# A change to a kernel

A Trainium2 kernel in Tile. Each change is traced through the code before it is run; then its result is given, and at the end why.

## The inputs

From the reference program:

~~~python
D_MODEL = 1024
BATCH = 1
SEQ = 1024
DEPTH = 1
CHUNK = 64
SUB = 16
N_SUB = CHUNK // SUB
EPS = 1e-6
A_HEADS = 8
A_DK = 128
A_KEY = A_HEADS * A_DK
A_DV = D_MODEL // A_HEADS
B_HEADS = 4
B_KEY = D_MODEL // 2
B_DK = B_KEY // B_HEADS
B_DV = D_MODEL // B_HEADS
B_RANK = 16
B_GATE_NORM = 16.0
C_HEADS = 8
C_DK = 128
C_KEY = C_HEADS * C_DK
C_DV = D_MODEL // C_HEADS
C_CONV = 4
C_QKV = 2 * C_KEY + D_MODEL
D_FF = 4 * D_MODEL
N_BRANCH = 3
SPLITS = (A_KEY, A_KEY, D_MODEL, D_MODEL,
          B_KEY, B_KEY, D_MODEL, B_RANK, D_MODEL,
          C_QKV, C_HEADS, C_HEADS, D_MODEL,
          N_BRANCH * D_MODEL)
N_IN = 2 * A_KEY + 2 * D_MODEL + 2 * B_KEY + 2 * D_MODEL + B_RANK + C_QKV + 2 * C_HEADS + D_MODEL + N_BRANCH * D_MODEL
_first_inputs = first_inputs
_narrow_inputs = first_inputs
D_MIX = D_MODEL
HEAD_DIM = 64
A_WIDTH = 3 * D_MIX // 8
A_HEADS_2 = A_WIDTH // HEAD_DIM
A_BLOCK = 128
B_WIDTH = 3 * D_MIX // 8
B_HEADS_2 = B_WIDTH // HEAD_DIM
def setup_inputs(seed=0):
    out = dict(first_inputs(seed))
    for name, value in second_inputs(seed + 1).items():
        if name != "x":
            out[name + "_2"] = value
    return out
def setup_inputs(seed=0):
    import zlib
    import numpy as np
    out = dict(_drawn_inputs(seed))
    spreads = {}
    factors = {'norm_mix_g_2': 8.0,
     'a_v_norm_g_2': 8.0,
     'a_spatial_w_2': 2.679,
     'a_spatial_b_2': 8.0,
     'b_conv_b_2': 8.0,
     'b_rg_w_2': 8.0,
     'b_rg_b_2': 64.0,
     'b_ig_w_2': 7.202,
     'b_ig_b_2': 64.0,
     'b_lambda_2': 4.785,
     'c_a_re_2': 64.0,
     'c_a_im_2': 39.048,
     'c_log_dt_2': 6.667,
     'c_b_re_2': 58.112,
     'c_b_im_2': 59.992,
     'c_c_re_2': 57.696,
     'c_c_im_2': 60.248,
     'c_glu_w_2': 7.092,
     'c_glu_b_2': 8.0,
     'mix_out_norm_g_2': 8.0,
     'norm_ffn_g_2': 8.0,
     'router_group_w_2': 4.708,
     'router_group_b_2': 8.0,
     'router_expert_w_2': 5.799,
     'router_expert_b_2': 64.0,
     'expert_w_gate_2': 4.708,
     'expert_w_up_2': 4.353,
     'expert_w_down_2': 4.366,
     'final_norm_g_2': 8.364}
    for name, (base, spread) in spreads.items():
        noise = np.random.default_rng([zlib.crc32(name.encode()), seed]).standard_normal(out[name].shape)
        drawn = base * np.exp(spread * noise) if base else spread * noise
        out[name] = jnp.asarray(drawn.astype(out[name].dtype))
    for name, factor in factors.items():
        out[name] = (out[name] * factor).astype(out[name].dtype)
    return out
~~~

## The kernel

This version passes the check below. Parts that the changes do not touch are left out, as marked.

~~~python
import math
from contextlib import ExitStack
import concourse.bass as bass
import concourse.tile as tile
from concourse import mybir
from concourse._compat import with_exitstack
import concourse._compat as _compat
def _quiet(msg, *args, **kwargs):
    pass
_compat.warn_once_per_call_stack = _quiet
_compat.log.warn_once_per_call_stack = _quiet
F32 = mybir.dt.float32
F32R = mybir.dt.float32r
I32 = mybir.dt.int32
U32 = mybir.dt.uint32
AF = mybir.ActivationFunctionType
OP = mybir.AluOpType
AX = mybir.AxisListType
PSUM = bass.MemoryType.PSUM
DRAM = bass.MemoryType.DRAM
PE = mybir.EngineType.PE
T = 1024
D = 1024
NT = 8
EPS = 1e-6
PASSES = ((0, 0), (0, 1), (1, 0))
def bcast_rows(ap, n, parts=128):
    return bass.AP(tensor=ap.tensor, offset=ap.offset, ap=[[0, parts], [1, n]])
class Kern:
    PRI, PRC = 4000, 8000
# ... lines 31 to 37 stand in the diff
        s.cst = ctx.enter_context(tc.tile_pool(name="cst", bufs=1))
        s.dr = ctx.enter_context(tc.tile_pool(name="dr", bufs=1, space=DRAM))
        s.pp = ctx.enter_context(tc.tile_pool(name="pp", bufs=1, space=PSUM))
        s.consts()
    def emit(s, name, ap, view=None):
        if name in s.dbg:
            d = s.dbg[name]
            s.nc.sync.dma_start(view(d) if view else d, ap)
    def pool(s, name, side=None):
        return s.tc.tile_pool(name=name, bufs=1, side=side, reuse_waits="tile")
    def mm(s, out, a, b, start=True, stop=True, **kw):
        n, m = math.prod(b.shape[1:]), math.prod(a.shape[1:])
        s.clk += (max(n, 2 * m) if b.dtype == F32R else 4 * max(n, m)) / 2400.0
        return s.nc.tensor.matmul(out, a, b, start=start, stop=stop, **kw)
    def tr(s, out, a, ident):
        s.clk += 0.107
        return s.nc.tensor.transpose(out, a, ident)
    def psd(s):
        return s.pp.tile([128, 512], F32, name="pd", tag="pd", bufs=4)
    def psl(s):
        return s.pp.tile([128, 512], F32, name="pl", tag="pl", bufs=2)
    def pss(s):
        return s.pp.tile([128, 512], F32, name="ps", tag="ps", bufs=1)
    def pst(s):
        return s.pp.tile([128, 512], F32, name="pt", tag="pt", bufs=1)
    def consts(s):
        nc, cst = s.nc, s.cst
        with s.pool("cw") as w:
            fi = w.tile([128, 128], I32, name="fi")
            nc.gpsimd.iota(fi, pattern=[[1, 128]], base=0, channel_multiplier=0)
            pi = w.tile([128, 128], I32, name="pi")
            nc.gpsimd.iota(pi, pattern=[[0, 128]], base=0, channel_multiplier=1)
            xo = w.tile([128, 128], I32, name="xo")
            nc.vector.tensor_tensor(xo, fi, pi, op=OP.bitwise_xor)
            xf = w.tile([128, 128], F32, name="xf")
            nc.vector.tensor_copy(xf, xo)
            df = w.tile([128, 128], I32, name="df")
            nc.gpsimd.iota(df, pattern=[[1, 128]], base=0, channel_multiplier=-1)
            dff = w.tile([128, 128], F32, name="dff")
            nc.vector.tensor_copy(dff, df)
            s.ident = cst.tile([128, 128], F32, name="ident")
            nc.vector.tensor_scalar(s.ident, dff, 0.0, None, op0=OP.is_equal)
            s.ge = cst.tile([128, 128], F32, name="ge")
            nc.vector.tensor_scalar(s.ge, dff, 0.0, None, op0=OP.is_ge)
            s.mneg = cst.tile([128, 128], F32, name="mneg")
            nc.vector.tensor_scalar(s.mneg, s.ge, 1.0, 1e30, op0=OP.subtract, op1=OP.mult)
            s.ones = cst.tile([128, 128], F32, name="ones")
            nc.vector.memset(s.ones, 1.0)
            s.gt = gt = cst.tile([128, 128], F32, name="gt")
            nc.vector.tensor_scalar(gt, dff, 0.0, None, op0=OP.is_gt)
            s.lev = {}
            for h in (1, 2, 4, 8, 16):
# ... lines 90 to 100 left out
    def split(s, dst, src, n):
        s.nc.scalar.copy(dst[:, 0], src)
        s.nc.vector.tensor_sub(dst[:, 1], src, dst[:, 0].bitcast(F32))
    def piece(s, parts, k, at=None):
        wp, tag, bufs = at or (s.wp, "wh", 3)
        raw = s.wp.tile([128, 512], F32, name="wr", tag="wr", bufs=2)
        off = 0
        for ap in parts:
            n = ap.shape[2]
            s.nc.sync.dma_start(raw.rearrange("p (k n) -> p k n", k=k)[:, :, off:off + n], ap)
            off += n
        w = wp.tile([128, 2, 512], F32R, name="wh", tag=tag, bufs=bufs)
        rv = raw.rearrange("p (k n) -> p k n", k=k)[:, :, :off]
# ... lines 114 to 121 left out
    def run(s, gen):
        for _ in gen:
            pass
    def g_dense_ch(s, hT, W, evac, ths=(0, 1), ns=(0, 1)):
        acc = {}
        for kp in range(4):
            for n in ns:
                for th in ths:
# ... lines 130 to 132 left out
                    for k in range(2):
                        for i, (a, b) in enumerate(PASSES):
# ... lines 135 to 142 left out
    def g_dense_tok(s, hT, W, evac, tps=range(4)):
        acc = {}
        for kp in range(4):
            for tp in tps:
# ... lines 147 to 149 left out
                for j in range(2):
                    t = 2 * tp + j
                    for k in range(2):
                        for i, (a, b) in enumerate(PASSES):
# ... lines 154 to 169 left out
    def drive(s, blocks, queues):
        cur, state = None, [None] * len(queues)
        while True:
            best, moved = None, False
            for n, q in enumerate(queues):
# ... lines 175 to 195 left out
            if cur is None:
                for i, (ok, fn) in enumerate(blocks[:s.AHEAD]):
                    if ok is None or ok():
                        cur = fn()
                        blocks.pop(i)
# ... lines 201 to 204 left out
            elif best is not None:
                s.clk = best
            else:
                assert not blocks and not any(state), "stuck"
                return
    def to_T(s, src, dst, t4):
        nc = s.nc
        for g in range(2):
            pt = s.psl()
            for k in range(4):
                nc.tensor.transpose(pt[:, k * 128:(k + 1) * 128],
                                    src[:, (4 * g + k) * 128:(4 * g + k + 1) * 128], s.ident)
# ... lines 217 to 221 left out
    def sumsq(s, pool, src, out1, n=1024):
        j = pool.tile([128, 1024], F32, name="sqj", tag="sqj", bufs=1)
        s.nc.scalar.activation(j[:, :n], src, AF.Square, accum_out=out1)
    def phase0(s, hT, wk):
        nc, A = s.nc, s.A
        g = wk.tile([128, D], F32, name="gain0", tag="gain", bufs=1)
        nc.scalar.dma_start(g, bcast_rows(A["ln_mix_pre"], D))
        x = A["x"][0].rearrange("(t p) d -> t p d", p=128)
        for t in range(NT):
            xt = wk.tile([128, D], F32, name="xt", bufs=3)
# ... lines 232 to 235 left out
            s.rsqrt(r, ss, 1.0 / D, EPS, 1)
            h = wk.tile([128, D], F32, name="h0", bufs=2)
# ... lines 238 to 242 left out
    def phase1(s):
        nc, tc, A = s.nc, s.tc, s.A
        O = s.OFF
        w_in = A["w_in"][0]
        yT_d = s.dr.tile([D, T], F32, name="yT_d")
        with ExitStack() as es:
            hp = es.enter_context(s.pool("hT1"))
# ... lines 250 to 253 left out
            s.wc = es.enter_context(s.pool("wc"))
            wk = es.enter_context(s.pool("wk"))
# ... lines 256 to 264 left out
    def units(s, hT, w_in, yT_d):
# ... lines 266 to 270 left out
        on = s.on
        def ready(tag, n):
            return lambda: free[tag] >= n
        def flush(j):
            if {("A", 2 * j), ("A", 2 * j + 1), ("B", j), ("C", 2 * j), ("C", 2 * j + 1)} <= flag:
                QF.append(s.flush_y(j, yT_d))
        def gate(key, tag, off_g, off_m, onorm):
# ... lines 278 to 282 left out
            return ready(tag, 1), fn
        s.Gs = {}
        blocks = []
        for j in range(4):
            for hh in range(2):
                h = 2 * j + hh
                P = dict(h=h, j=j, hh=hh)
                def cqk(P=P, h=h):
# ... lines 291 to 293 left out
                    QC.append(s.chain_c(P, flush))
# ... lines 295 to 299 left out
                def aqf(h=h, j=j, hh=hh):
                    free["ia"] -= 3
                    qkf = yield from s.branch_a(hT, w_in, h)
                    QA.append(s.gla(qkf, ("A", h), j, hh * 128, 128, hh * 128, 0.5, True, flush))
# ... lines 304 to 307 left out
                blocks += [(ready("ic", 2), cqk), (ready("ic", 1), cv)]
                if hh == 0:
                    blocks.append((ready("V", 1), v))
                blocks += [(ready("ia", 3), aqf),
                           gate(("GA", h), "G", O["a_g"] + h * 128, O["m"] + h * 128, on["hgrn_onorm"]),
                           gate(("GC", h), "Gc", O["c_g"] + h * 128, O["m"] + 2048 + h * 128,
                                on["gdn_onorm"])]
            def bqk(j=j):
                free["ia"] -= 3
                qkf = yield from s.branch_b(hT, w_in, j)
                QA.append(s.gla(qkf, ("B", j), j, 0, 256, 0, 128.0 ** -0.5, False, flush))
            blocks.append((lambda: free["ia"] >= 3 and "small1" in flag, bqk))
            for e in range(2):
                blocks.append(gate(("GB", j, e), "G", O["b_g"] + j * 256 + e * 128,
                                   O["m"] + 1024 + j * 256 + e * 128,
                                   on["gla_onorm"][:, e * 128:(e + 1) * 128]))
            blocks.append((ready("V", 1), lambda v=v, j=j: v(j, O["b_v"], "VB")))
        s.drive(blocks, [QC, QF, QA])
    def params1(s):
        nc, A, cst = s.nc, s.A, s.cst
# ... lines 328 to 345 left out
        s.on = {}
# ... lines 347 to 355 left out
    def small1(s, hT, w_in):
        nc, A, cst, wk = s.nc, s.A, s.cst, s.wk
        O = s.OFF
        raw = s.wc.tile([128, 8, 32], F32, name="wsr", tag="be", bufs=1)
        v = w_in.rearrange("(k p) n -> p k n", p=128)
        nc.scalar.dma_start(raw[:, :, 0:16], v[:, :, O["b_gk"]:O["b_gk"] + 16])
        nc.scalar.dma_start(raw[:, :, 16:32], v[:, :, O["c_a"]:O["c_a"] + 16])
        ws = s.wc.tile([128, 2, 256], F32R, name="wss", tag="br", bufs=1)
        s.split(ws, raw.rearrange("p k n -> p (k n)"), 256)
        sm = s.wc.tile([32, T], F32, name="sm", tag="E", bufs=1)
        for th in range(2):
            ps = s.psl()
            for k in range(8):
                for i, (a, b) in enumerate(PASSES):
# ... lines 370 to 377 left out
        for h in range(4):
            f = s.wc.tile([128, T], F32, name="fb", tag="raw", bufs=s.B_RAW)
# ... lines 380 to 440 left out
        rw = s.wc.tile([64, 256], F32, name="rw", tag="oc", bufs=1)
        nc.vector.tensor_copy(rw, pr[:64, :256])
        for i in range(2):
            nc.scalar.dma_start(s.rows[i], rw[:, i * 128:(i + 1) * 128])
        s.flag.add("small1")
        yield 4.0
    def gates(s, hT, w_in, off_g, off_m, onorm, tag="G", bufs=2):
# ... lines 448 to 451 left out
        def ev(tp, ps):
            t = wk.tile([128, 2, 256], F32, name="tg", tag="te", bufs=s.B_TE)
# ... lines 454 to 461 left out
    def finish(s, y, po, cs, dv, G, gc, rho, osc, first):
# ... lines 463 to 480 left out
        for i, c in enumerate(cs):
# ... lines 482 to 489 left out
    def gla(s, qkf, key, j, vc, dv, gc, osc, first, flush):
# ... lines 491 to 505 left out
        while h <= 64:
# ... lines 507 to 518 left out
            elif h == 32:
# ... lines 520 to 601 left out
    def branch_a(s, hT, w_in, h):
# ... lines 603 to 607 left out
        def ev(n, th, ps):
            x = slice(th * 512, (th + 1) * 512)
            t = wk.tile([128, 512], F32, name="ta", tag="te", bufs=s.B_TE)
# ... lines 611 to 631 left out
    def flush_y(s, j, yT_d):
# ... lines 633 to 635 left out
        for n in range(2):
            for g in range(2):
# ... lines 638 to 640 left out
                o = wk.tile([128, 512], F32, name="yo", tag="te", bufs=s.B_TE)
# ... lines 642 to 646 left out
    def conv_silu(s, R, ci, role):
        nc, wk = s.nc, s.wk
        acc = s.wc.tile([128, T], F32, name=f"cv_{role}", tag="ic", bufs=4)
        nc.scalar.activation(acc, R, AF.Copy, scale=s.cw[:, 3, ci:ci + 1])
        for i in range(1, 4):
            nc.vector.scalar_tensor_tensor(acc[:, i:], R[:, :T - i], s.cw[:, 3 - i, ci:ci + 1],
                                           acc[:, i:], op0=OP.mult, op1=OP.add)
        for th in range(2):
            x = slice(th * 512, (th + 1) * 512)
            t = wk.tile([128, 512], F32, name="ct", tag="te", bufs=s.B_TE)
# ... lines 657 to 659 left out
    def conv_block(s, hT, W, cis):
        nc, wk = s.nc, s.wk
        outs = []
        R = {}
        def ev(n, th, ps):
            if th == 0:
                R[n] = s.wc.tile([128, T], F32, name="raw", tag="raw", bufs=s.B_RAW)
            nc.scalar.copy(R[n][:, th * 512:(th + 1) * 512], ps)
            if th == 1:
                outs.append(s.conv_silu(R[n], cis[n], n))
        yield from s.g_dense_ch(hT, W, ev, ns=range(len(cis)))
        return outs
    def tok_ss(s, src, keep, ss):
        nc, wk = s.nc, s.wk
        for g in range(2):
            pt = s.pst()
            for c in range(4):
                s.tr(pt[:, c * 128:(c + 1) * 128], src[:, (4 * g + c) * 128:(4 * g + c + 1) * 128], s.ident)
# ... lines 678 to 692 left out
        be = s.wc.tile([128, 8, 128], F32, name="be", tag="be", bufs=1)
# ... lines 694 to 735 left out
        P.update(Kt=Kt, kT=kT, N=be, Q=E)
# ... lines 737 to 766 left out
    def inverse(s, P):
# ... lines 768 to 808 left out
        lo, up = slice(0, 64), slice(64, 128)
        ps = s.pst()
        for c in range(8):
            s.mm(ps[up, c * 64:(c + 1) * 64], N[lo, c, up], X[lo, c, lo],
                 tile_position=(0, 64))
        nc.vector.tensor_copy(Tm[up], ps[up].rearrange("p (c i) -> p c i", c=8))
        yield s.W_T
        ps = s.pst()
        for c in range(8):
            s.mm(ps[lo, c * 64:(c + 1) * 64], Tm[up, c], Y[up, c, up],
                 tile_position=(64, 0))
        nc.scalar.mul(Y[lo, :, up], ps[lo].rearrange("p (c i) -> p c i", c=8), -1.0)
        yield s.W_T
    def chain_c(s, P, flush):
# ... lines 823 to 830 left out
        while True:
# ... lines 832 to 884 left out
    def gain(s, pool, name):
        g = pool.tile([128, D], F32, name="gain", tag="gain", bufs=2)
        s.nc.scalar.dma_start(g, bcast_rows(s.A[name], D))
        return g
    def residual(s, pool, row, x_src, x_dst, gpost, gnext, hT, t, hr=2):
        nc = s.nc
        xt = pool.tile([128, D], F32, name="xr", tag="xr", bufs=2)
        nc.sync.dma_start(xt, x_src.rearrange("(t p) d -> t p d", p=128)[t])
        h = pool.tile([128, D], F32, name="hr", tag="hr", bufs=hr)
# ... lines 894 to 896 left out
        s.rsqrt(st[:, 1:2], st[:, 0:1], 1.0 / D, EPS, 1)
# ... lines 898 to 900 left out
        s.rsqrt(st[:, 3:4], st[:, 2:3], 1.0 / D, EPS, 1)
        nc.vector.scalar_tensor_tensor(h, xt, st[:, 3:4], gnext, op0=OP.mult, op1=OP.mult)
        s.to_T(h, hT[t // 4], t % 4)
    def phase2(s, hp, yT_d, x1_d):
        nc, tc, A = s.nc, s.tc, s.A
# ... lines 906 to 908 left out
        with s.pool("pw") as pw, s.pool("p2") as pl:
            yT = [hp.tile([128, 2, 8, 512], F32R, name="yT", tag="hT", bufs=2) for _ in range(2)]
            W = []
            for k in range(8):
                for kw in {0: (0, 1, 2, 3), 4: (4, 5, 6, 7)}.get(k, ()):
                    W.append([s.piece([w[:, kw:kw + 1, nh * 512:(nh + 1) * 512]], 1,
                                      (pw, "wo", 14) if kw < 7 else (pl, "wo", 2)) for nh in range(2)])
# ... lines 916 to 922 left out
            for t in range(8):
                o1 = pl.tile([128, D], F32, name="o1", tag="o1", bufs=3)
                ps = [s.psd(), s.psd()]
                for k in range(8):
                    for nh in range(2):
                        for i, (a, b) in enumerate(PASSES):
                            nc.tensor.matmul(ps[nh], yT[t // 4][:, a, k, (t % 4) * 128:(t % 4) * 128 + 128],
                                             W[k][nh][:, b, 0], start=(k == 0 and i == 0),
                                             stop=(k == 7 and i == 2))
                for nh in range(2):
                    nc.scalar.copy(o1[:, nh * 512:(nh + 1) * 512], ps[nh])
# ... lines 934 to 937 left out
    def phase3(s, hp, hT, x1_d, x2_d):
        nc, tc, A = s.nc, s.tc, s.A
        up, down = A["w_up"][0], A["w_down"][0]
        dv = down.rearrange("(f p) n -> p f n", p=128)
        hN = [None, None]
        with s.pool("p3") as pl:
            acc = pl.tile([128, 8, D], F32, name="acc")
            ups = {}
            def expand(fb):
                U = ups[fb] = {}
                def ev(n, th, ps):
                    if th == 0:
                        U[n] = pl.tile([128, 2, T], F32R, name="uT", tag="uT", bufs=s.LATE * 2)
# ... lines 951 to 956 left out
                s.dense_ch(hT, s.wcols(up, (fb * 256, 256)), ev)
            def contract(fbs, P, t, nh):
# ... lines 959 to 966 left out
                o = acc[:, t, nh * 512:(nh + 1) * 512]
# ... lines 968 to 972 left out
            def rows(fb, nh, at=None):
                return [s.piece([dv[:, 2 * fb + k:2 * fb + k + 1, nh * 512:(nh + 1) * 512]], 1, at)
                        for k in range(2)]
            for fb in range(16 - s.LATE):
                expand(fb)
                for nh in range(2):
                    P = rows(fb, nh)
                    for t in range(8):
                        contract([fb], [P], t, nh)
# ... lines 982 to 984 left out
            late = list(range(16 - s.LATE, 16))
            for fb in late:
                expand(fb)
            with s.pool("p3b") as pb:
                gp = s.gain(pb, "ln_mlp_post")
                gn = s.gain(pb, "norm_mix_g_2")
                P = [[rows(fb, nh, (pb, "wd", 4 * s.LATE - 2) if nh == 0 or fb < 15 else None)
                      for fb in late] for nh in range(2)]
                for t in range(8):
                    for nh in range(2):
                        contract(late, P[nh], t, nh)
# ... lines 996 to 1007 left out
    def s5_tables(s, pl):
        nc, A, cst = s.nc, s.A, s.cst
        V = nc.vector
        src = pl.tile([8, 3, 2, 64], F32, name="s5src")
        for i, n in enumerate(("c_a_re_2", "c_a_im_2")):
            nc.scalar.dma_start(src[:, i], A[n][0].rearrange("(g q) p -> q g p", g=2))
        ldt = pl.tile([8, 2], F32, name="ldt")
        nc.scalar.dma_start(ldt, A["c_log_dt_2"][0].rearrange("(g q) -> q g", g=2))
        V.tensor_copy(src[:, 2], ldt[:, :, None].to_broadcast([8, 2, 64]))
        pt = s.pst()
        for i in range(3):
            nc.tensor.transpose(pt[:, i * 8:(i + 1) * 8], src[:, i].rearrange("q g p -> q (g p)"),
# ... lines 1020 to 1022 left out
        are, aim, dt = k[:, 0], k[:, 1], k[:, 2]
# ... lines 1024 to 1042 left out
        P = pl.tile([128, 2, 9, 8], F32, name="s5P")
# ... lines 1044 to 1070 left out
        for i, n in enumerate(("c_b_re_2", "c_b_im_2")):
# ... lines 1072 to 1078 left out
        for i, n in enumerate(("c_c_re_2", "c_c_im_2")):
# ... lines 1080 to 1114 left out
        for g4 in range(4):
            ps = s.psl()
            for gi in range(4):
                g = g4 * 4 + gi
                gg, q = divmod(g, 8)
# ... lines 1120 to 1148 left out
        while n < 128:
# ... lines 1150 to 1156 left out
    def phase4(s, hp, hT, x2_d, x3_d, hn_d):
        nc, tc, A = s.nc, s.tc, s.A
        pl = s.p4
# ... lines 1160 to 1165 left out
        def load_cols(name, n, k=1):
            t = pl.tile([128, k, n], F32, name=name.replace("_2", "p"))
            for i in range(k):
                src = A[name][0] if k == 1 else A[name][0][i]
                nc.scalar.dma_start(t[:, i], src.rearrange("(m p) -> p m", p=128))
# ... lines 1171 to 1198 left out
        for i, n in enumerate(("b_rg_w_2", "b_ig_w_2")):
# ... lines 1200 to 1202 left out
        cx = [t4("cx") for _ in range(2)]
# ... lines 1204 to 1223 left out
        hs.append(s.rglru(pl, t4, bx[2], 2, cw, cb, rgb, igb, m4, gw))
        s.dense_ch(hT, s.wcols(w, (1280, 256)), ev_b(4))
        for m in range(3):
            nc.vector.tensor_mul(hs[m], hs[m], bg[m])
            yB.append(hs[m])
# ... lines 1229 to 1246 left out
        bs = pl.tile([128, 3, 128], F32, name="spb")
        for e in range(2):
            src = A["a_spatial_b_2"][0]
            nc.scalar.dma_start(bs[e * 64:(e + 1) * 64],
                                bass.AP(tensor=src.tensor, offset=src.offset + e * 128,
# ... lines 1252 to 1256 left out
        vt = [t4("vt").rearrange("p (b d) -> p b d", b=8) for _ in range(3)]
# ... lines 1258 to 1270 left out
        for m in range(3):
            u = uv[3 + m]
            for g in range(2):
# ... lines 1274 to 1280 left out
                nc.vector.tensor_add(t, ps.rearrange("p (b i) -> p b i", b=4),
                                     bs[:, m:m + 1].to_broadcast([128, 4, 128]))
                uu = u[:, g * 512:(g + 1) * 512]
                nc.vector.tensor_mul(uu, uu, t.rearrange("p b i -> p (b i)"))
            yA.append(u)
        return s.project(hp, t4, e9, yA, yB, yC, x2_d, x3_d, hn_d)
# ... lines 1287 to 1314 left out
    def s5_front(s, pl, t4, e, cx):
# ... lines 1316 to 1324 left out
        src = cxp_d.rearrange("g (q c) s n -> s c (g q) n", c=16)
        for st in range(8):
            nc.scalar.dma_start(X[(7 - st) * 16:(8 - st) * 16], src[st])
# ... lines 1328 to 1343 left out
        R = t4("s5R").rearrange("p (q n) -> p q n", q=8)
        V.tensor_copy(R, s.r8[:, :, None].to_broadcast([128, 8, 128]))
        nc.gpsimd.memset(R[:, :, 0:1], 0.0)
        Rf = R.rearrange("p q n -> p (q n)")
# ... lines 1348 to 1357 left out
        for i in range(2):
# ... lines 1359 to 1366 left out
            S.append(ov)
        def back(dcol, glb):
# ... lines 1369 to 1375 left out
            y_d = s.dr.tile([8, 16, 16, 128], F32, name="s5y_d")
            for g4 in range(4):
                ps = s.psl()
                for gi in range(4):
                    g = g4 * 4 + gi
                    gg, q = divmod(g, 8)
# ... lines 1382 to 1390 left out
                nc.scalar.dma_start(y_d.rearrange("s c g n -> (s c) g n")[:, g4 * 4:g4 * 4 + 4], yo)
# ... lines 1392 to 1394 left out
            for g in range(2):
                yc = t4("s5yc")
                ycv = yc.rearrange("p (s n) -> p s n", s=8)
                for q in range(8):
                    nc.scalar.dma_start(ycv[q * 16:(q + 1) * 16],
                                        y_d.rearrange("s c g n -> g c s n")[g * 8 + q])
# ... lines 1401 to 1404 left out
                yg.append(yc)
            out = []
            for n in range(2):
# ... lines 1408 to 1421 left out
                out.append(y)
            return out
        return back
    def project(s, hp, t4, e9, yA, yB, yC, x2_d, x3_d, hn_d):
        nc, tc, A, pl = s.nc, s.tc, s.A, s.p4
# ... lines 1427 to 1439 left out
        yT = [hp.tile([128, 2, 8, 512], F32R, name="y2T", tag="hT", bufs=2) for _ in range(2)]
        xv = x2_d.rearrange("(t p) d -> t p d", p=128)
        o1 = []
        def normed(Y, k0, scale, mul):
            acc = t4("ysq")
            for i, y in enumerate(Y):
# ... lines 1446 to 1457 left out
            for k, y in enumerate(Y, k0):
# ... lines 1459 to 1470 left out
        def partial(ks, r):
            for cb in range(4):
                x = slice(cb * 256, (cb + 1) * 256)
                acc = [s.psd() for _ in range(4)]
                for kk in (ks[:2], ks[2:]):
# ... lines 1476 to 1478 left out
                    for t in range(8):
                        o = acc[t // 2][:, t % 2 * 256:(t % 2 + 1) * 256]
                        for n, k in enumerate(kk):
                            for i, (a, b) in enumerate(PASSES):
# ... lines 1483 to 1489 left out
        for t in range(8):
            o1.append(t4("o1"))
            nc.sync.dma_start(o1[t], xv[t])
# ... lines 1493 to 1495 left out
        PA = [e9("pA", F32R).rearrange("p a b c -> p (a b c)")[:, :2048]
              .rearrange("p (n a c) -> p n a c", n=2, a=2) for _ in range(3)]
        for k in range(3):
            for nh in range(2):
                raw = s.wp.tile([128, 512], F32, name="wr", tag="wr", bufs=2)
                nc.sync.dma_start(raw, w[:, k, nh * 512:(nh + 1) * 512])
                s.split(PA[k][:, nh], raw, 512)
        gn = t4("gn")
        nc.scalar.dma_start(gn, bcast_rows(A["norm_ffn_g_2"], D))
        for t in range(8):
            x = o1[t]
            for nh in range(2):
                ps = s.psd()
                for k in range(3):
                    for i, (a, b) in enumerate(PASSES):
                        nc.tensor.matmul(ps, lhs(t, a, k), PA[k][:, nh, b],
                                         start=(k == 0 and i == 0), stop=(k == 2 and i == 2))
                add(x[:, nh * 512:(nh + 1) * 512], ps, rA, t)
            nc.sync.dma_start(x3_d.rearrange("(t p) d -> t p d", p=128)[t], x)
# ... lines 1515 to 1517 left out
            s.rsqrt(st[:, 1:2], st[:, 0:1], 1.0 / D, EPS, 1)
            V.scalar_tensor_tensor(h, x, st[:, 1:2], gn, op0=OP.mult, op1=OP.mult)
            nc.sync.dma_start(hn_d.rearrange("(t p) d -> t p d", p=128)[t], h)
# ... lines 1521 to 1532 left out
    def route(s, pl, lg):
# ... lines 1534 to 1575 left out
        s.gate = tl("gate", 2, 8, pl=s.mo)
# ... lines 1577 to 1579 left out
        V.tensor_scalar(m1, p, 1.0, None, op0=OP.add)
        V.reciprocal(m1, m1)
        V.tensor_mul(s.gate[:, 0], m1, gw)
        V.tensor_mul(s.gate[:, 1], s.gate[:, 0], p)
        OH = tl("OH", 2, 8, 16)
        for i, o in enumerate((o1, o2)):
            V.tensor_mul(OH[:, i].rearrange("p t (g e) -> p t g e", g=4),
                         ohg[:, :, :, None].to_broadcast([128, 8, 4, 4]),
                         o[:, :, None, :].to_broadcast([128, 8, 4, 4]))
        M = tl("M", 8, 16)
        V.tensor_add(M, OH[:, 0], OH[:, 1])
        C = tl("C", 9, 16)
        V.memset(C[:, 0], 0.0)
        for t in range(8):
            V.tensor_add(C[:, t + 1], C[:, t], M[:, t])
        ps = s.pss()
        nc.tensor.matmul(ps[:, 0:128], s.gt, M.rearrange("p t e -> p (t e)"), start=True, stop=False)
        nc.tensor.matmul(ps[:, 0:128], s.ones, C[:, :8].rearrange("p t e -> p (t e)"), start=False,
                         stop=True)
        pc = s.pst()
        nc.tensor.matmul(pc[:, 0:16], s.ones, C[:, 8], start=True, stop=True)
        s.cnt = tl("cnt", 16, dt=I32, pl=s.mo)
        V.tensor_copy(s.cnt, pc[:, 0:16])
        rk = tl("rk2", 8, 16)
        V.scalar_tensor_tensor(rk, io.to_broadcast([128, 8, 16]), 1024.0,
                               ps[:, 0:128].rearrange("p (t e) -> p t e", t=8), op0=OP.mult, op1=OP.add)
        dq = tl("dq", 2, 8, dt=I32)
        df = tl("destf", 2, 8)
        for i in range(2):
            V.tensor_mul(pr, OH[:, i], rk)
            V.tensor_reduce(df[:, i], pr, axis=AX.X, op=OP.add)
        V.tensor_copy(dq, df)
        di = tl("di", 2, 2, 8, dt=I32)
        V.tensor_scalar(di[:, 0], dq, 127, None, op0=OP.bitwise_and)
        V.tensor_scalar(di[:, 1], dq, 7, None, op0=OP.logical_shift_right)
        dc = tl("dc", 2, 2, 8)
        V.tensor_copy(dc, di)
        for i in range(2):
            HP = tl(f"HP{i}", 8, 128)
            HQ = tl(f"HQ{i}", 8, 128)
            i128 = s.iof[:, None, :].to_broadcast([128, 8, 128])
            V.tensor_tensor(HP, i128, dc[:, 0, i, :, None].to_broadcast([128, 8, 128]), op=OP.is_equal)
            V.tensor_tensor(HQ, i128, dc[:, 1, i, :, None].to_broadcast([128, 8, 128]), op=OP.is_equal)
            V.tensor_mul(HQ, HQ, s.tokf[:, i, :, None].to_broadcast([128, 8, 128]))
            for t in range(8):
                nc.tensor.matmul(pc[:, 128:256], HP[:, t], HQ[:, t], start=(i == 0 and t == 0),
                                 stop=(i == 1 and t == 7), skip_group_check=True)
        e0 = tl("e0", 128)
        V.tensor_scalar(e0, pc[:, 128:256], 0.0, s.dump, op0=OP.is_equal, op1=OP.mult)
        V.scalar_tensor_tensor(e0, pc[:, 128:256], -1.0, e0, op0=OP.add, op1=OP.add)
        s.ir = s.mo.tile([128, 128], I32, name="ir")
# ... lines 1631 to 1656 stand in the diff
            def gather(e, b, tag, bufs, when=None):
                x = pl.tile([128, D], F32, name="xg", tag=tag, bufs=bufs)
                if when is None:
                    fetch(e, b, x)
                else:
                    with tc.If(when):
                        fetch(e, b, x)
                return x
            def fetch(e, b, x):
                nc.gpsimd.indirect_dma_start(
                    out=x, out_offset=None, in_=hn_d,
                    in_offset=bass.IndirectOffsetOnAxis(ap=s.ia[:, 8 * e + b:8 * e + b + 1], axis=0))
            def turn(x, xT):
                for g in range(2):
                    pt = s.psl()
                    for k in range(4):
                        nc.tensor.transpose(pt[:, k * 128:(k + 1) * 128],
                                            x[:, (4 * g + k) * 128:(4 * g + k + 1) * 128], s.ident)
                    pv = pt.rearrange("p (k t) -> p k t", k=4)
# ... lines 1676 to 1688 stand in the diff
                def piece(i):
                    if i < len(pre):
# ... lines 1691 to 1697 stand in the diff
                    for kp in range(4):
                        for w in range(2):
                            pc = piece(8 * fh + 2 * kp + w)
                            for b in range(nb):
                                for k in range(2):
                                    for i, (x, y) in enumerate(PASSES):
                                        nc.tensor.matmul(
                                            P[b][w][:, f], xTs[b][:, x, 2 * kp + k], pc[:, y, k],
                                            start=(fh == 0 and kp == 0 and k == 0 and i == 0),
# ... lines 1707 to 1713 stand in the diff
                        pt = s.psl()
                        for k in range(2):
                            nc.tensor.transpose(pt[:, k * 128:(k + 1) * 128], t[:, k * 128:(k + 1) * 128],
                                                s.ident)
                        pv = pt[:, :256].rearrange("p (k t) -> p k t", k=2)
                        hi = hT[b][:, 0, 2 * fh:2 * fh + 2]
                        nc.scalar.copy(hi, pv)
                        V.tensor_sub(hT[b][:, 1, 2 * fh:2 * fh + 2], pv, hi.bitcast(F32))
                Q = [[s.psd(), s.psd()] for _ in range(nb)]
                for k in range(4):
                    for nh in range(2):
                        pc = piece(16 + 2 * k + nh)
                        for b in range(nb):
                            for i, (x, y) in enumerate(PASSES):
                                nc.tensor.matmul(Q[b][nh], hT[b][:, x, k], pc[:, y, 0],
                                                 start=(k == 0 and i == 0), stop=(k == 3 and i == 2))
                    if k == 1:
                        tail()
                for b in range(nb):
                    yo = pl.tile([128, D], F32, name="yo2", tag="yo2", bufs=2)
                    nc.scalar.copy(yo[:, :512], Q[b][0])
                    V.tensor_copy(yo[:, 512:], Q[b][1])
                    o = e * 8 + blocks[b]
                    nc.gpsimd.indirect_dma_start(
                        out=y_d, out_offset=bass.IndirectOffsetOnAxis(ap=s.ir[:, o:o + 1], axis=0),
                        in_=yo, in_offset=None)
# ... lines 1740 to 1805 stand in the diff
                    nc.sync.dma_start(y, y_d[i * T + t * 128:i * T + t * 128 + 128])
                    ys.append(y)
                for i in range(2):
                    V.scalar_tensor_tensor(x, ys[i], s.gate[:, i, t:t + 1], x, op0=OP.mult, op1=OP.add)
                st = pl.tile([128, 2], F32, name="st7", bufs=4)
                nc.scalar.activation(ys[0], x, AF.Square, accum_out=st[:, 0:1])
                s.rsqrt(st[:, 1:2], st[:, 0:1], 1.0 / D, EPS, 1)
                V.scalar_tensor_tensor(x, x, st[:, 1:2], gf, op0=OP.mult, op1=OP.mult)
                nc.scalar.dma_start(ov[t], x)
    def main(s):
        nc, tc = s.nc, s.tc
        dt = lambda n, *sh: s.dr.tile(list(sh), F32, name=n)
        x1_d, x2_d, x3_d, hn_d = (dt(n, T, D) for n in ("x1_d", "x2_d", "x3_d", "hn_d"))
        y_d = dt("y_d", 2 * T + 128, D)
        with ExitStack() as ds:
            s.wp = ds.enter_context(s.pool("wp"))
            yT_d = s.phase1()
            s.second(ds, yT_d, x1_d, x2_d, x3_d, hn_d, y_d)
    def second(s, ds, yT_d, x1_d, x2_d, x3_d, hn_d, y_d):
        with ExitStack() as es:
            s.mo = es.enter_context(s.pool("mo", "right"))
            hp = ds.enter_context(s.pool("hp"))
            hT = s.phase2(hp, yT_d, x1_d)
            hT = s.phase3(hp, hT, x1_d, x2_d)
            with s.pool("p4") as s.p4:
                lg = s.phase4(hp, hT, x2_d, x3_d, hn_d)
            ds.close()
# ... lines 1833 to 1846 stand in the diff
    "w_up", "w_down", "norm_mix_g_2", "w_in_2", "a_v_norm_g_2", "a_spatial_w_2", "a_spatial_b_2",
    "b_conv_w_2", "b_conv_b_2", "b_rg_w_2", "b_rg_b_2", "b_ig_w_2", "b_ig_b_2", "b_lambda_2", "c_a_re_2",
    "c_a_im_2", "c_log_dt_2", "c_b_re_2", "c_b_im_2", "c_c_re_2", "c_c_im_2", "c_d_2", "c_glu_w_2",
    "c_glu_b_2", "mix_out_norm_g_2", "w_out_2", "norm_ffn_g_2", "router_group_w_2", "router_group_b_2",
    "router_expert_w_2", "router_expert_b_2", "expert_w_gate_2", "expert_w_up_2", "expert_w_down_2",
    "final_norm_g_2",
]
def kernel(**inputs):
    import numpy as _np
    import concourse.bacc as _bacc
    from concourse.bass_utils import run_bass_kernel_spmd as _run
    nc = _bacc.Bacc("TRN2", target_bir_lowering=False, num_devices=1)
    arrays, args = {}, {}
    for name in _INS:
        a = _np.ascontiguousarray(inputs[name])
        arrays[f"in_{name}_dram"] = a
        args[name] = nc.dram_tensor(f"in_{name}_dram", a.shape, mybir.dt.from_np(a.dtype),
                                    kind="ExternalInput").ap()
    out = nc.dram_tensor("out_0_dram", (1, T, D), F32, kind="ExternalOutput").ap()
    with tile.TileContext(nc, schedule_with_timeline_sim=True) as tc:
        with ExitStack() as ctx:
            Kern(ctx, tc, args, out[0], None).main()
    r = _run(nc, [arrays], core_ids=[0])
    return r.results[0]["out_0_dram"]
~~~

## The check

Each version is built for the chip and then run in the instruction-level simulator with its race detector on. The run must end, and the outputs must be finite and agree with the reference within bounds. A version can fail by a data race, a semaphore race, a deadlock, NaN or inf, wrong values, a read of memory that it has not written, or a refusal by the build. The simulator fills memory that was never written with NaN and refuses most reads of bytes that still belong to an earlier tile. Tile gives a tile its slot at its first write; tiles of one tag take their slots in the order in which the code first writes them, while other ready work may be reordered; a deadlock over slots is found when the kernel is built.

## Change 1, to the kernel above

~~~diff
--- before.py
+++ after.py
@@ -31,7 +31,7 @@
     AHEAD = 6
     W_Q0, W_LV, W_S, W_FI, W_T, W_H, W_BI = 3.0, 2.2, 1.0, 4.5, 1.3, 1.0, 40.0
     W_FL, W_PC, W_R = 12.0, 14.0, 1.0
-    B_RAW, B_TE, LATE = 2, 2, 2
+    B_RAW, B_TE, LATE, B_RW = 2, 2, 2, 15
     def __init__(s, ctx, tc, A, out, dbg):
         s.ctx, s.tc, s.nc, s.A, s.out, s.dbg = ctx, tc, tc.nc, A, out, dbg or {}
         s.clk = 0.0
@@ -1631,26 +1631,28 @@
         V.tensor_copy(s.ir, e0)
         s.ia = s.mo.tile([128, 128], I32, name="ia")
         V.tensor_single_scalar(s.ia, s.ir, 1023, op=OP.bitwise_and)
-    def raw(s, e):
-        nc, A, pl = s.nc, s.A, s.rw[e % 2]
-        wgu = [A[f"expert_w_{n}_2"][0][e].rearrange("(k p) n -> p k n", p=128) for n in ("gate", "up")]
-        wd = A["expert_w_down_2"][0][e].rearrange("(k p) n -> p k n", p=128)
-        gu, d, loads = [[None, None], [None, None]], [], []
-        for fh in range(2):
-            for w in range(2):
-                gu[w][fh] = t = pl.tile([128, 8, 256], F32, name="rw", tag=f"rw{w}{fh}")
-                loads.append((t, wgu[w][:, :, fh * 256:(fh + 1) * 256]))
-        for kh in range(2):
-            t = pl.tile([128, 2, 1024], F32, name="rwd", tag=f"rwd{kh}")
-            loads.append((t, wd[:, 2 * kh:2 * kh + 2]))
-            d.append(t)
-        def src(i):
-            if i < 16:
-                return gu[i % 2][i // 8][:, 2 * (i % 8 // 2):2 * (i % 8 // 2) + 2]
-            k, nh = divmod(i - 16, 2)
-            return d[k // 2][:, k % 2:k % 2 + 1, nh * 512:(nh + 1) * 512]
-        return loads, src
-    def moe(s, R, hn_d, y_d):
+    def load(s, n):
+        A, P = s.A, s.parts
+        while len(P) < min(n, 100):
+            e, i = divmod(len(P), 6)
+            if e == 16:
+                v, k = s.x3v[:, 2 * i:2 * i + 2], 2
+            elif i < 4:
+                v = A[("expert_w_gate_2", "expert_w_up_2")[i % 2]][0][e].rearrange("(k p) n -> p k n", p=128)
+                v, k = v[:, :, i // 2 * 256:(i // 2 + 1) * 256], 8
+            else:
+                v = A["expert_w_down_2"][0][e].rearrange("(k p) n -> p k n", p=128)
+                v, k = v[:, 2 * i - 8:2 * i - 6], 2
+            t = s.rw.tile([128, k, 2048 // k], F32, name="part", tag="rw", bufs=s.B_RW)
+            s.nc.sync.dma_start(t, v)
+            P.append(t)
+    def weight(s, e, i):
+        P = s.parts[6 * e:6 * e + 6]
+        if i < 16:
+            return P[i // 8 * 2 + i % 2][:, 2 * (i % 8 // 2):2 * (i % 8 // 2) + 2]
+        k, nh = divmod(i - 16, 2)
+        return P[4 + k // 2][:, k % 2:k % 2 + 1, nh * 512:(nh + 1) * 512]
+    def moe(s, hn_d, y_d):
         nc, tc, A = s.nc, s.tc, s.A
         V = nc.vector
         with s.pool("me") as pl:
@@ -1676,13 +1678,13 @@
                     hi = xT[:, 0, 4 * g:4 * g + 4]
                     nc.scalar.copy(hi, pv)
                     V.tensor_sub(xT[:, 1, 4 * g:4 * g + 4], pv, hi.bitcast(F32))
-            def cut(src, i, w):
+            def cut(e, i, w):
                 k = 2 if i < 16 else 1
                 hv = w[:, 0].rearrange("p (k n) -> p k n", k=k)
-                x = src(i)
+                x = s.weight(e, i)
                 nc.scalar.copy(hv, x)
                 V.tensor_sub(w[:, 1].rearrange("p (k n) -> p k n", k=k), x, hv.bitcast(F32))
-            def body(e, src, xTs, blocks, pre, tail):
+            def body(e, xTs, blocks, pre, tail):
                 nb = len(blocks)
                 P = [[s.psd(), s.psd()] for _ in range(nb)]
                 hT = [pl.tile([128, 2, 4, 128], F32R, name="ehT", tag="ehT", bufs=2) for _ in range(nb)]
@@ -1691,7 +1693,7 @@
                         w = pre[i]
                     else:
                         w = pl.tile([128, 2, 512], F32R, name="pc", tag="pc", bufs=4)
-                        cut(src, i, w)
+                        cut(e, i, w)
                     return w.rearrange("p a (k n) -> p a k n", k=2 if i < 16 else 1)
                 for fh in range(2):
                     f = slice(fh * 256, (fh + 1) * 256)
@@ -1707,7 +1709,7 @@
                                             stop=(fh == 1 and kp == 3 and k == 1 and i == 2),
                                             skip_group_check=True)
                     for b in range(nb):
-                        t = pl.tile([128, 256], F32, name="et", tag="et", bufs=3)
+                        t = pl.tile([128, 256], F32, name="et", tag="et", bufs=2)
                         nc.scalar.activation(t, P[b][0][:, f], AF.Tanh, scale=0.5)
                         V.scalar_tensor_tensor(t, t, 1.0, P[b][0][:, f], op0=OP.add, op1=OP.mult)
                         V.scalar_tensor_tensor(t, t, 0.5, P[b][1][:, f], op0=OP.mult, op1=OP.mult)
@@ -1740,66 +1742,55 @@
             cnt = {}
             def ahead(e):
                 c = cnt[e] = nc.values_load(s.cnt[0:1, e:e + 1], min_val=0, max_val=1024)
-                return [gather(e, b, f"xg{b}", 2, c > 128 if b else None) for b in range(2)]
-            def xt0():
-                return pl.tile([128, 2, 8, 128], F32R, name="xT", tag="xT0", bufs=2)
-            def ready(e, src, xT, pre):
-                turn(x[e][0], xT)
+                return [gather(e, b, f"xg{b}", 1 + b, c > 128 if b else None) for b in range(2)]
+            XT = pl.tile([128, 2, 8, 128], F32R, name="xT0")
+            pre = [pl.tile([128, 2, 512], F32R, name=f"pre{i}") for i in range(2)]
+            def ready(e):
+                turn(x[e][0], XT)
                 for i, w in enumerate(pre):
-                    cut(src, i, w)
-            def pres():
-                return [pl.tile([128, 2, 512], F32R, name="pre", tag=f"pre{i}", bufs=2) for i in range(2)]
+                    cut(e, i, w)
             x = {0: ahead(0)}
-            XT, pre = xt0(), pres()
-            ready(0, R, XT, pre)
+            ready(0)
             x[1] = ahead(1)
             nop = lambda: None
             for e in range(16):
-                last = e == 15
-                if not last:
-                    loads, Rn = s.raw(e + 1)
-                    for d, v in loads:
-                        nc.sync.dma_start(d, v)
-                    XTn, pren = xt0(), pres()
-                tail = nop if last else (lambda: ready(e + 1, Rn, XTn, pren))
+                s.load(6 * e + s.B_RW)
+                tail = nop if e == 15 else (lambda: ready(e + 1))
                 XT1 = pl.tile([128, 2, 8, 128], F32R, name="xT", tag="xT1", bufs=1)
                 c = cnt[e]
                 with tc.If(c > 256) as more:
                     xl = [gather(e, b, "xgl", 2) for b in (2, 3)]
                     turn(x[e][1], XT1)
-                    body(e, R, [XT, XT1], (0, 1), pre, tail)
-                    def late(bs, xs):
+                    def late(xs):
                         for y, d in zip(xs, (XT, XT1)):
                             turn(y, d)
-                        body(e, R, [XT, XT1][:len(bs)], bs, [], nop)
+                    body(e, [XT, XT1], (0, 1), pre, lambda: late(xl))
                     with tc.If(c > 384) as two:
-                        late((2, 3), xl)
+                        body(e, [XT, XT1], (2, 3), [], tail)
                     with two.Else():
-                        late((2,), xl)
+                        body(e, [XT], (2,), [], tail)
                     with tc.If(c > 512):
                         for bs in ((4, 5), (6, 7)):
-                            late(bs, [gather(e, b, "xgl", 2) for b in bs])
+                            late([gather(e, b, "xgl", 2) for b in bs])
+                            body(e, [XT, XT1], bs, [], nop)
+                        tail()
                 with more.Else():
                     with tc.If(c > 128) as two:
                         turn(x[e][1], XT1)
-                        body(e, R, [XT, XT1], (0, 1), pre, tail)
+                        body(e, [XT, XT1], (0, 1), pre, tail)
                     with two.Else():
-                        body(e, R, [XT], (0,), pre, tail)
+                        body(e, [XT], (0,), pre, tail)
                 if e < 14:
                     x[e + 2] = ahead(e + 2)
-                if not last:
-                    R, XT, pre = Rn, XTn, pren
-    def combine(s, y_d, x3_d):
+    def combine(s, y_d):
         nc, tc, A = s.nc, s.tc, s.A
         V = nc.vector
         with s.pool("p7") as pl:
             gf = pl.tile([128, D], F32, name="gf")
             nc.scalar.dma_start(gf, bcast_rows(A["final_norm_g_2"], D))
-            xv = x3_d.rearrange("(t p) d -> t p d", p=128)
             ov = s.out.rearrange("(t p) d -> t p d", p=128)
             for t in range(8):
-                x = pl.tile([128, D], F32, name="xo", bufs=4)
-                nc.sync.dma_start(x, xv[t])
+                x = s.parts[96 + t // 2][:, t % 2]
                 ys = []
                 for i in range(2):
                     y = pl.tile([128, D], F32, name=f"yg{i}", bufs=4)
@@ -1833,14 +1824,14 @@
             s.third(lg, x3_d, hn_d, y_d)
     def third(s, lg, x3_d, hn_d, y_d):
         with ExitStack() as rs:
-            s.rw = [rs.enter_context(s.pool(n, "right")) for n in ("rwa", "rwb")]
-            loads, R = s.raw(0)
-            for d, v in loads:
-                s.nc.sync.dma_start(d, v)
+            s.rw = rs.enter_context(s.pool("rw", "right"))
+            s.parts = []
+            s.x3v = x3_d.rearrange("(t p) d -> p t d", p=128)
+            s.load(s.B_RW)
             with s.pool("rt") as rt:
                 s.route(rt, lg)
-            s.moe(R, hn_d, y_d)
-        s.combine(y_d, x3_d)
+            s.moe(hn_d, y_d)
+            s.combine(y_d)
 _INS = [
     "x", "ln_mix_pre", "ln_mix_post", "ln_mlp_pre", "ln_mlp_post", "w_in", "hgrn_lb_logits", "gla_w_gk",
     "gla_b_gk", "gdn_conv", "gdn_a_log", "gdn_dt_bias", "hgrn_onorm", "gla_onorm", "gdn_onorm", "w_out",
~~~

### Trace

1. Hunks in order.
 - Constants: adds `B_RW` = 15.
 - `raw` goes. `load(n)` and `weight(e, i)` replace it: one tag `rw`, 15 slots, tiles [128, 8, 256] or [128, 2, 1024], listed in `s.parts`.
 - `cut` and `body` take `e` in place of a `src` closure.
 - Tag `et` goes from 3 slots to 2.
 - `xg0` goes from 2 slots to 1; `xg1` stays at 2. `XT` and `pre0`, `pre1` become single tiles rewritten in place.
 - Expert loop: `late` only turns, and runs as the tail of the first body. `tail` moves to the second body and runs again under `c > 512`.
 - `combine` takes x from parts 96..99, not from fresh loads of `x3_d`.
 - `third`: one `rw` pool on the right, kept open over `combine`.

2. Shapes and indices of `load`. Expert parts 0..3: `i % 2` picks gate or up, `i // 2` picks the 256-column half. k=8 gives [128, 8, 256], 8192 bytes per partition. Parts 4 and 5 are rows 2i-8 of the down weight: 0..1 and 2..3, k=2, [128, 2, 1024], also 8192 bytes. `weight` reads `P[i // 8 * 2 + i % 2]`: i=0 gives part 0 (gate, half 0), i=9 gives part 3 (up, half 1). In `body`, `piece(8 * fh + 2 * kp + w)` has i // 8 = fh and i % 2 = w, with k pair i % 8 // 2 = kp. Piece 16+2k+nh reads part 4 + k // 2, row k % 2. All agree with the removed `src`.

3. Are parts present when read? `third` calls `s.load(15)`: parts 0..14. `ready(0)` cuts pieces 0 and 1, so parts 0 and 1. At e=0, `s.load(15)` adds none; the body uses 0..5 and its tail uses 6 and 7. At e=7, `s.load(57)` brings the list to 0..56; the body uses 42..47, the tail 48 and 49. At e=15 the target 105 is cut to 100. Every read follows its load in program order.

4. Could a load wait for a slot whose reader comes later? At e=1 parts 15..20 take the slots of 0..5, whose last readers are in the bodies of e=0, all already emitted. At e=7 parts 51..56 replace 36..41, expert 6's. At e=14 parts 93..98 replace 78..83, expert 13's; at e=15 part 99 replaces 84, expert 14's. No new tile depends on a later reader, so the ring has no cycle.

5. The x3 parts. `divmod(96, 6)` is (16, 0) and `divmod(99, 6)` is (16, 3), so `s.x3v[:, 2 * i:2 * i + 2]` covers t=0..7. `x3v` is set before the first `load`. Its rearrangement "p t d" gives row t*128+p. In `combine`, `s.parts[96 + t // 2][:, t % 2]` is [128, 1024] for that t. `x3_d` is written in `project`, which precedes `third`. The tile is then altered in place by the two `scalar_tensor_tensor` lines; nothing reads the original afterwards, and `s.combine(y_d)` now stands inside `rs`, so the bytes still belong to `rw`.

6. `xg0` with a single slot. `x = {0: ahead(0)}`, then `ready(0)` turns `x[0][0]`, then `ahead(1)` writes the slot. In trip e the tail turns `x[e+1][0]`, and only after the Ifs does `ahead(e + 2)` write it again. Trip e+1 reads only `x[e+1][1]`. The last: `ahead(15)` is at e=13, after the tail that turned `x[14][0]`. For `xg1`, `x[e][1]` and `x[e+1][1]` are live, two slots; `x[e+2][1]` follows the last read of `x[e][1]`.

7. Can the single `XT` be overwritten while expert e still needs it? With c ≤ 256 the tail runs at k==1 of the down phase, after all gate/up matmuls reading `XT`; the down matmuls read `hT`. The copy into `hi` is a write after those reads on one tile, which Tile orders. `pre` was read at pieces 0 and 1 of the same body, earlier still.

8. The branch c > 256, with c=300. The first body uses blocks 0 and 1 with `pre`, and its tail is `late(xl)`: blocks 2 and 3 into `XT`, `XT1`. The second body, (2,), has `[]` for pre and so cuts all 24 pieces itself; its tail prepares e+1 in `XT` and `pre`. With c=400 it is (2, 3), same tail.

9. With c=600 the second body's tail has put e+1 in `XT`; then `late` of blocks 4, 5 and of 6, 7 overwrites it. Does trip e+1 start with block 6's rows? The final `tail()` turns `x[e+1][0]` again and recuts `pre`; `ahead(e + 2)` has not yet run, and parts 6e+6 and 6e+7 remain loaded. The state is right again. At e=15 the tail is `nop`.

10. PSUM. A body holds four `pd` slots for P, then four for Q; Q's first writes follow P's last reads in the activations. Tails use `psl`, two slots, released by the ACT copy and the VectorE subtraction. The longer tail `late(xl)` makes four `psl` tiles in a row, each drained by instructions that need only `XT` or `XT1` to be free, as shown in step 7. Nothing there waits on Q.

11. `et` with two slots: nb=2 makes two tiles per half, each consumed by transposes in its own iteration before the next needs a slot.

12. Space in `me`, KiB: xg0 4, xg1 8, xT0 8, pre 8, xT1 8, xgl 8, ehT 8, pc 16, et 2, yo2 8; 78. `rw` adds 15 × 8 = 120, so 198. Before it was 99 + 96 = 195, so growth is 3 KiB. The Trainium skill's page on SBUF gives about 208 KiB usable, leaving about 10 for `cst` and `mo`. Printed members of these: five 512-byte masks, plus `ir` and `ia` at 512 each and small ones, some 3.6 KiB. Level masks, gains and s5 constants are in lines left out, so the total cannot be formed. In `combine`: 120 + 4 + 32 is far below.

13. Engines: the part loads use the sync queue into SBUF, where completion is by the semaphores Tile emits. In-place vector operands are SBUF float32 of equal shape. No wait that a removed block supplied is still needed: the old double tiles carried no other ordering.

14. Weighing: no printed line yields a wrong read or a cycle. The riskiest new access is the reuse of `XT` across the c > 512 branch, closed by the last `tail()`. The remaining risk is the 3 KiB growth against unseen constants, a refusal at build. The forecast is that the version will pass.

Verdict before the run: it passes the check (chance of passing: 77 in 100).

### Result

The version passed the check.

## Why change 1 passed

A near version deadlocked:

~~~text
DeadlockException: Deadlock detected!
Tile pre_26727 (needed by I-27083, InstTensorCopy from kernel.py::1683) is waiting for a slot of tag 'pre0' of pool 'me' (bufs=1); all of that tag's slots are held by pre_26671.
Tile pre_26728 (needed by I-27085, InstTensorCopy from kernel.py::1683) is waiting for a slot of tag 'pre1' of pool 'me' (bufs=1); all of that tag's slots are held by pre_26672.
Tile xT_26726 (needed by I-27074, InstTensorCopy from kernel.py::1677) is waiting for a slot of tag 'xT0' of pool 'me' (bufs=1); all of that tag's slots are held by xT_26670.
[cut]
~~~

From that version to this one (the hunks that bear on the fault; 6 others are left out):

~~~diff
--- before.py
+++ after.py
@@ -1742,29 +1744,17 @@
                 c = cnt[e] = nc.values_load(s.cnt[0:1, e:e + 1], min_val=0, max_val=1024)
                 return [gather(e, b, f"xg{b}", 1 + b, c > 128 if b else None) for b in range(2)]
-            def xt0():
-                return pl.tile([128, 2, 8, 128], F32R, name="xT", tag="xT0", bufs=1)
-            def ready(e, src, xT, pre):
-                turn(x[e][0], xT)
+            XT = pl.tile([128, 2, 8, 128], F32R, name="xT0")
+            pre = [pl.tile([128, 2, 512], F32R, name=f"pre{i}") for i in range(2)]
+            def ready(e):
+                turn(x[e][0], XT)
                 for i, w in enumerate(pre):
-                    cut(src, i, w)
-            def pres():
-                return [pl.tile([128, 2, 512], F32R, name="pre", tag=f"pre{i}", bufs=1) for i in range(2)]
+                    cut(e, i, w)
             x = {0: ahead(0)}
-            XT, pre = xt0(), pres()
-            ready(0, R, XT, pre)
+            ready(0)
             x[1] = ahead(1)
             nop = lambda: None
             for e in range(16):
-                last = e == 15
-                if last:
-                    x3 = [s.rw.tile([128, 2, D], F32, name="x3", tag="rw", bufs=15) for _ in range(4)]
-                    for i, d in enumerate(x3):
-                        nc.sync.dma_start(d, x3_d.rearrange("(t p) d -> p t d", p=128)[:, 2 * i:2 * i + 2])
-                else:
-                    loads, Rn = s.raw(e + 1)
-                    for d, v in loads:
-                        nc.sync.dma_start(d, v)
-                    XTn, pren = xt0(), pres()
-                tail = nop if last else (lambda: ready(e + 1, Rn, XTn, pren))
+                s.load(6 * e + s.B_RW)
+                tail = nop if e == 15 else (lambda: ready(e + 1))
                 XT1 = pl.tile([128, 2, 8, 128], F32R, name="xT", tag="xT1", bufs=1)
                 c = cnt[e]
@@ -1772,28 +1762,26 @@
                     xl = [gather(e, b, "xgl", 2) for b in (2, 3)]
                     turn(x[e][1], XT1)
-                    body(e, R, [XT, XT1], (0, 1), pre, tail)
-                    def late(bs, xs):
+                    def late(xs):
                         for y, d in zip(xs, (XT, XT1)):
                             turn(y, d)
-                        body(e, R, [XT, XT1][:len(bs)], bs, [], nop)
+                    body(e, [XT, XT1], (0, 1), pre, lambda: late(xl))
                     with tc.If(c > 384) as two:
-                        late((2, 3), xl)
+                        body(e, [XT, XT1], (2, 3), [], tail)
                     with two.Else():
-                        late((2,), xl)
+                        body(e, [XT], (2,), [], tail)
                     with tc.If(c > 512):
                         for bs in ((4, 5), (6, 7)):
-                            late(bs, [gather(e, b, "xgl", 2) for b in bs])
+                            late([gather(e, b, "xgl", 2) for b in bs])
+                            body(e, [XT, XT1], bs, [], nop)
+                        tail()
                 with more.Else():
                     with tc.If(c > 128) as two:
                         turn(x[e][1], XT1)
-                        body(e, R, [XT, XT1], (0, 1), pre, tail)
+                        body(e, [XT, XT1], (0, 1), pre, tail)
                     with two.Else():
-                        body(e, R, [XT], (0,), pre, tail)
+                        body(e, [XT], (0,), pre, tail)
                 if e < 14:
                     x[e + 2] = ahead(e + 2)
-                if not last:
-                    R, XT, pre = Rn, XTn, pren
-        return x3
-    def combine(s, y_d, x3):
+    def combine(s, y_d):
         nc, tc, A = s.nc, s.tc, s.A
         V = nc.vector
~~~

It holds because `XT`, `pre0` and `pre1` are now each one tile for the whole expert loop, rewritten in place by `ready(e)`. A write to a tile that already has its slot waits for earlier accesses to it and needs no new slot.

The near version made a new tile per expert with `bufs=1`, and `tail` made its first write. The message names `xT_26726`, `pre_26727` and `pre_26728` waiting on `xT_26670`, `pre_26671` and `pre_26672`. The code supplies the rest. The first `tail` in code order is passed to the body under `c > 256`. The old `XT` is still used later: `late` turns into it, and the bodies under `more.Else()` read it. The old `pre` is used later only in those `more.Else()` bodies. The deciding rule is that a tile gets its slot at its first write and a held slot is freed after all its accessors, in whichever branch they stand. The new tile therefore waits for code placed after it. The message does not name those accessors, so they are likely. The kernel before the change had the same order, and `bufs=2` protected it.

In-place reuse must also keep the values right. `late(xl)` is now the first body's tail and `tail` moves to the second. Under `c > 512`, the last `tail()` restores `XT` after blocks 4 to 7 overwrote it.

On a chip. No chip run of this version is shown, and a pass in the simulator leaves that open.

The trace in hindsight. Steps 7 to 9 decided it: they follow `XT` and `pre` through the branches and close on the in-place write and the last `tail()`. One gap remains. Step 4 asks whether a tile could wait for a later reader, but only of `rw`; the readers under `more.Else()`, which deadlocked the near version, are not weighed.

Step 6 is false in "Trip e+1 reads only `x[e+1][1]`": the tail of trip e+1 also turns `x[e+2][0]`, from the `xg0` slot.

Step 10 is false in placing P's last reads in the activations: the VectorE `scalar_tensor_tensor` lines read `P[b][0]` after the activation, and they alone read `P[b][1]`. Its conclusion stands, since those lines also precede Q's first writes.

Step 12 rested on constants in left-out lines. Its sums recount to 78, 198 and 195 KiB, and the passing build settles that the space suffices. Whether the run took the `c > 512` branch is not printed.

To carry over. When a double-buffered tile is cut to one slot, check whether its successor's first write stands, in code order, before any remaining access to the old tile, counting If and Else branches alike. A single tile rewritten in place avoids the slot wait, but its contents must then be followed through each branch.
